# A change to a kernel

A Trainium2 kernel in raw Bass. Each change is traced through the code before it is run; then its result is given, and at the end why.

## The inputs

From the reference program:

~~~python
D_MODEL = 1024
BATCH = 1
SEQ = 1024
DEPTH = 1
GRID_W = 64
CTX_LEN = 256
D_MIX = D_MODEL
D_MLSTM = D_MIX // 2
D_CONV = D_MIX - D_MLSTM
M_HEADS = 4
V_DIM = D_MLSTM // M_HEADS
QK_DIM = V_DIM // 2
D_QK = M_HEADS * QK_DIM
N_GATES = 4 * M_HEADS
CHUNK = 128
CONV_WIDTH = 31
N_EXPERTS = 64
TOP_K = 8
D_EXPERT = D_MODEL // 4
D_SHARED = D_EXPERT
ROUTE_SCALE = 2.5
EXPERT_BLOCK = 128
EPS = 1e-6
IN_SPLITS = (D_QK, 2 * D_QK, 2 * D_QK + D_MLSTM, 2 * D_QK + 2 * D_MLSTM,
             2 * D_QK + 2 * D_MLSTM + N_GATES, 2 * D_QK + 2 * D_MLSTM + N_GATES + D_CONV)
D_IN = 2 * D_QK + 2 * D_MLSTM + N_GATES + 2 * D_CONV
CHUNK_2 = 64
LEFT_CHUNKS = 8
BAND = LEFT_CHUNKS + 1
ATTN_HEADS = 8
HEAD_DIM = 64
D_ATTN = ATTN_HEADS * HEAD_DIM
MAX_REL = 256
REL_FUTURE = CHUNK_2 - 1
N_REL = REL_FUTURE + MAX_REL + 1
D_SSM = D_MODEL // 2
SSM_GROUP = 16
SSM_GROUPS = D_SSM // SSM_GROUP
SSM_STATE = 64
STEP_MIN = 0.001
STEP_MAX = 0.1
N_BRANCH = 2
N_GROUPS = 4
TOP_K_2 = 2
def setup_inputs(seed=0):
    out = dict(first_inputs(seed))
    for name, value in second_inputs(seed + 1).items():
        if name != "x":
            out[name + "_2"] = value
    return out
def setup_inputs(seed=0):
    import zlib
    import numpy as np
    out = dict(_drawn_inputs(seed))
    spreads = {}
    factors = {'conv_ln_b': 2.819,
     'mix_norm_gain_2': 3.657,
     'b_gate_2': 8.0,
     'q_gain_2': 8.0,
     'k_gain_2': 5.985,
     'rel_bias_2': 5.44,
     'ssm_lambda_re_2': 64.0,
     'ssm_log_step_2': 18.887,
     'ssm_b_re_2': 31.728,
     'ssm_b_im_2': 24.624,
     'ssm_c_re_2': 28.848,
     'ssm_c_im_2': 24.952,
     'b_glu_2': 23.275,
     'group_bias_2': 46.705,
     'expert_bias_2': 33.413,
     'ssm_lambda_im_2': 6.289,
     'ffn_norm_gain_2': 4.721}
    for name, (base, spread) in spreads.items():
        noise = np.random.default_rng([zlib.crc32(name.encode()), seed]).standard_normal(out[name].shape)
        drawn = base * np.exp(spread * noise) if base else spread * noise
        out[name] = jnp.asarray(drawn.astype(out[name].dtype))
    for name, factor in factors.items():
        out[name] = (out[name] * factor).astype(out[name].dtype)
    return out
~~~

## The kernel

This version passes the check below. Parts that the changes do not touch are left out, as marked.

~~~python
import math
from contextlib import ExitStack
import concourse.bass as bass
from concourse import mybir
F32 = mybir.dt.float32
F32R = mybir.dt.float32r
I32 = mybir.dt.int32
ACT = mybir.ActivationFunctionType
ALU = mybir.AluOpType
AX_X = mybir.AxisListType.X
P = 128
D = 1024
KD = D // P
# ... lines 14 to 43 left out
    def link(self, eng, ins):
        self.then(ins)
        self.wait(eng)
# ... lines 47 to 51 left out
    sb = lambda name, shape, dt=F32: nc.alloc_sbuf_tensor(name, shape, dt)
    s.psum = nc.alloc_psum_tensor("psum", [P, 8 * 512], F32)
    s.bank = [s.psum[:, i * 512:(i + 1) * 512] for i in range(8)]
    s.ident = sb("ident", [P, P])
# ... lines 56 to 72 left out
    s.act_c = Chain(nc, "act_own")
# ... lines 74 to 90 left out
def stage_condition(s):
    nc, A = s.nc, s.A
    with nc.sbuf_tensor("v1", [P, P], F32) as v1, nc.sbuf_tensor("v2", [18, P], F32) as v2, \
            nc.sbuf_tensor("v3", [TAPS * KC, P], F32) as v3, \
            nc.sbuf_tensor("wada", [P, 2, KD, D], F32) as wada, \
            nc.sbuf_tensor("c_part", [P, 2, D], F32) as part:
# ... lines 97 to 200 left out
class LaterSections:
    TILES, KH = 8, KD // 2
    def __init__(self, s, at, slots, part, gain_row):
        self.s, self.at, self.slots, self.part, self.gain_row = s, at, slots, part, gain_row
# ... lines 205 to 226 left out
    def multiply(self, dve, q):
        s, c = self.s, self.s.dve_c
        j, kh = divmod(q, 2)
        dve.wait_ge(self.ada_in[q % 2], 16 * (q // 2 + 1))
        if kh == 0 and j >= 2:
            dve.wait_ge(self.tile_done, self.at[j - 2] + 1)
        to = self.part[:, j % 2, :]
        for k in range(self.KH):
            w, scale = self.slots[q % 2][:, k, :], s.cond[:, kh * self.KH + k, 0:1]
            if kh == 0 and k == 0:
                c.link(dve, dve.tensor_scalar(to, w, scale, None, ALU.mult))
            else:
                c.link(dve, dve.scalar_tensor_tensor(to, w, scale, to, ALU.mult, ALU.add))
        dve.sem_inc(self.ada_used, 1)
# ... lines 241 to 265 left out
def stage_norm(s, name, src, n_tiles, dst, gain, shift, loaded=None, rows_to=None, sums=None, keep=None):
    nc = s.nc
    G = min(4, n_tiles)
    with nc.sbuf_tensor(f"{name}_sq", [P, 2, D], F32) as sq, \
            nc.sbuf_tensor(f"{name}_xn", [P, n_tiles, D], F32) as xn, \
            nc.sbuf_tensor(f"{name}_ss", [P, n_tiles], F32) as ss, \
            nc.sbuf_tensor(f"{name}_rs", [P, n_tiles], F32) as rs:
        summed, inverted, rooted = sem(s, f"{name}_summed"), sem(s, f"{name}_inverted"), sem(s, f"{name}_rooted")
        normed, turned, moved_a, moved_v = (sem(s, f"{name}_{x}") for x in ("normed", "turned", "moved_a", "moved_v"))
# ... lines 275 to 334 left out
def stage_norm_rows(s, name, dst, gain, shift, rows_to, keep):
    nc = s.nc
    G = 4
    with nc.sbuf_tensor(f"{name}_xn", [P, NT, D], F32) as xn, nc.sbuf_tensor(f"{name}_gain", [P, D], F32) as gain_row, \
            nc.sbuf_tensor(f"{name}_shift", [P, D], F32) as shift_row, \
            nc.sbuf_tensor(f"{name}_ss", [P, NT], F32) as ss, nc.sbuf_tensor(f"{name}_rs", [P, NT], F32) as rs:
        inverted, rooted, spread = sem(s, f"{name}_inverted"), sem(s, f"{name}_rooted"), sem(s, f"{name}_spread")
        scaled, normed_v, normed_p = (sem(s, f"{name}_{x}") for x in ("scaled", "normed_v", "normed_p"))
        turned, moved_a, moved_v, kept, src_kept, shift_set = (sem(s, f"{name}_{x}") for x in ("turned", "moved_a", "moved_v", "kept", "src_kept", "shift_set"))
# ... lines 344 to 351 left out
        with nc.Block() as block:
# ... lines 353 to 362 left out
            def _(act):
                act.wait_ge(inverted, 1)
                act.activation(rs[:, :], ss[:, :], ACT.Sqrt).then_inc(rooted, 1)
                if shift:
                    act.wait_ge(spread, 2)
                    act.activation(whole(shift_row[:, :]), split(s.psum[:, 1024:2048]), ACT.Copy).then_inc(shift_set, 1)
                for i in range(1, KD * NT // G, 2):
                    g, k = divmod(i, KD)
                    act.wait_ge(turned, i + 1)
                    act.activation(dst[:, k, g * G * P:(g + 1) * G * P], s.bank[i % 8][:, 0:G * P], ACT.Copy).then_inc(moved_a, 1)
# ... lines 373 to 381 left out
            def _(dve):
# ... lines 383 to 399 left out
                for i in range(0, KD * NT // G, 2):
                    g, k = divmod(i, KD)
                    dve.wait_ge(turned, i + 1)
                    dve.tensor_copy(dst[:, k, g * G * P:(g + 1) * G * P], s.bank[i % 8][:, 0:G * P]).then_inc(moved_v, 1)
            @block.tensor
            def _(pe):
# ... lines 406 to 410 left out
                for i in range(KD * NT // G):
# ... lines 412 to 420 left out
                    last.then_inc(turned, 1)
# ... lines 422 to 427 left out
    for j, before in reversed(list(enumerate((8, 10, 12, 14, 16, 18, 42, 45)))):
        plan.insert(before, ("ada", j, 0))
    return plan
def stage_project(s):
# ... lines 432 to 441 left out
    with nc.sbuf_tensor("w_ring", [P, 2, KD, 512], F32) as ring:
# ... lines 443 to 449 left out
        with nc.Block() as block, nc.sbuf_tensor("b_gt", [P, 2, N_GT], F32) as b_gt, \
                nc.sbuf_tensor("w_gt", [P, KD, N_GT], F32) as w_gt, \
                nc.sbuf_tensor("ada_slot", [P, KD // 2, 512], F32) as slot, nc.sbuf_tensor("ada_part", [P, 2, 512], F32) as part, \
# ... lines 453 to 513 left out
            def _(dve):
# ... lines 515 to 518 left out
                for i, (kind, a, n) in enumerate(plan):
# ... lines 520 to 534 left out
                    elif kind == "v":
                        moved = dve.tensor_tensor(s.v_aug[:, a, :, 0:DV], bank[:, :].rearrange("p (h v) -> p h v", h=H1),
                                                  b_v.rearrange("p (h v) -> p h v", h=H1), ALU.add)
                    elif kind == "gt":
                        moved = dve.tensor_tensor(s.gates[:, a, :], bank[:, 0:N_GT], b_gt[:, 0, :], ALU.add)
# ... lines 540 to 545 left out
                    else:
# ... lines 547 to 551 left out
                        moved = dve.scalar_tensor_tensor(to, bank[:, :].rearrange("p (r w) -> p r w", w=GRID), bias,
# ... lines 553 to 557 left out
            def _(act):
                n_sig = 0
                for i, (kind, a, n) in enumerate(plan):
# ... lines 561 to 567 left out
                    if kind == "kt":
                        act.activation(s.k_tok[:, a, :], bank[:, 0:2 * P], ACT.Copy).then_inc(moved_a, 1)
# ... lines 570 to 587 left out
def stage_gates(s):
    nc = s.nc
    V = {n: nc.sbuf_tensor(f"g_{n}", [P, STEPS, 2, H1], F32) for n in ("LI", "FG", "AB", "MN", "BT", "TOT", "CM", "MT", "tmp", "tmp2")}
    with ExitStack() as ctx:
# ... lines 592 to 598 left out
        with nc.Block() as block:
            @block.vector
            def _(dve):
# ... lines 602 to 613 left out
                dve.tensor_tensor(flat(V["FG"]), flat(V["MN"]), flat(V["AB"]), ALU.subtract).then_inc(lf_ready, 1)
# ... lines 615 to 620 left out
                dve.tensor_tensor(flat(s.E), flat(V["LI"]), flat(V["BT"]), ALU.subtract).then_inc(e_ready, 1)
# ... lines 622 to 656 left out
            def _(pe):
# ... lines 658 to 663 left out
                pe.transpose(s.bank[3][0:NCOL, 0:P], flat(s.E), s.ident[:, :]).then_inc(e_turned, 1)
                pe.wait_ge(scans_ready, 2)
                pe.transpose(s.bank[4][:, 0:NCOL], ET[:, 1, :], s.ident[0:NCOL, 0:NCOL])
                pe.transpose(s.bank[4][:, P:P + NCOL], ET[:, 2, :], s.ident[0:NCOL, 0:NCOL]).then_inc(scans_turned, 1)
                pe.wait_ge(mt_ready, 1)
                pe.transpose(s.bank[5][0:NCOL, 0:P], flat(V["tmp"]), s.ident[:, :]).then_inc(mt_turned, 1)
            @block.gpsimd
            def _(pool):
                pool.wait_ge(e_ready, 1)
                pool.partition_all_reduce(flat(s.EM), flat(s.E), P, bass.bass_isa.ReduceOp.max).then_inc(e_max, 1)
# ... lines 674 to 676 left out
    sb = lambda name, shape: s.mixer.enter_context(nc.sbuf_tensor(name, shape, F32))
# ... lines 678 to 694 left out
    s.E, s.EM, s.MX, s.EI, s.EN, s.WS, s.EA = (sb(n, [P, STEPS, 2, H1]) for n in ("E", "EM", "MX", "EI", "EN", "WS", "EA"))
# ... lines 696 to 865 left out
def stage_mix(s):
    nc, A = s.nc, s.A
    N = 512
    with nc.sbuf_tensor("sqh", [P, NT, D_V], F32) as sqh, nc.sbuf_tensor("norm_g", [P, D_V], F32) as norm_g, \
# ... lines 870 to 872 left out
        h_ready, turned, moved_v, moved_a = (sem(s, f"x_{x}") for x in ("h_ready", "turned", "moved_v", "moved_a"))
        mean_done, centred, squared, var_done, y_inv, y_root, y_ready = (sem(s, f"x_{x}") for x in ("mean_done", "centred", "squared", "var_done", "y_inv", "y_root", "y_ready"))
        with nc.Block() as block:
# ... lines 876 to 885 left out
            def _(pe):
# ... lines 887 to 897 left out
                for i in range(2 * H1):
# ... lines 899 to 905 left out
                    last.then_inc(turned, 1)
            @block.vector
            def _(dve):
# ... lines 909 to 935 left out
                for i in range(0, 2 * H1, 2):
                    g, k = divmod(i, H1)
                    dve.wait_ge(turned, i + 1)
                    dve.tensor_copy(s.hT[:, k, g * N:(g + 1) * N], s.bank[4 + i % 4][:, :]).then_inc(moved_v, 1)
            @block.scalar
            def _(act):
# ... lines 942 to 949 left out
                for i in range(1, 2 * H1, 2):
                    g, k = divmod(i, H1)
                    act.wait_ge(turned, i + 1)
                    act.activation(s.hT[:, k, g * N:(g + 1) * N], s.bank[4 + i % 4][:, :], ACT.Copy).then_inc(moved_a, 1)
# ... lines 954 to 959 left out
class Post:
    def __init__(self, s, name, y, post, stack, loaded=None, x_back=None):
# ... lines 962 to 964 left out
        self.ss = stack.enter_context(s.nc.sbuf_tensor(f"{name}_pss", [P, NT], F32))
# ... lines 966 to 968 left out
    def scalar(self, act, t):
        one = self.ss[:, t:t + 1]
        act.activation(self.sq[:, 0, :], self.y[:, t % self.slots, :], ACT.Square, accum_out=one).then_inc(self.summed, 1)
        act.wait_ge(self.inverted, t + 1)
        act.activation(one, one, ACT.Sqrt).then_inc(self.rooted, 1)
# ... lines 974 to 986 left out
    def vector(self, dve, t):
        one = self.ss[:, t:t + 1]
        dve.wait_ge(self.summed, t + 1)
        self.s.dve_c.link(dve, dve.tensor_scalar(one, one, 1.0 / D, EPS, ALU.mult, ALU.add))
        dve.reciprocal(one, one).then_inc(self.inverted, 1)
        dve.wait_ge(self.rooted, t + 1)
        y = self.y[:, t % self.slots, :]
        dve.scalar_tensor_tensor(y, y, one, self.gain, ALU.mult, ALU.mult).then_inc(self.scaled, 1)
# ... lines 995 to 999 left out
def stage_out(s, name, src_T, src_low, w_src, post, x_src=None, bias_src=None, src_high=None):
    nc = s.nc
    with ExitStack() as stack:
        sb = lambda n, shape: stack.enter_context(nc.sbuf_tensor(f"{name}_{n}", shape, F32))
# ... lines 1004 to 1017 left out
        R = lambda ap: ap.bitcast(F32R)
        inline = Post(s, name, y, post, stack, (x_in, 16 * NT)) if post is not None else None
        def src_part(eng, k):
            eng.wait_ge(src_cut, k + 1)
            eng.tensor_tensor(R(src_low[:, k, :]), src_T[:, k, :], src_high[:, k, :], ALU.subtract).then_inc(src_ready[k % 2], 1)
        with nc.Block() as block:
# ... lines 1024 to 1051 left out
            def _(act):
                for k in range(KD):
                    act.activation(R(src_high[:, k, :]), src_T[:, k, :], ACT.Copy).then_inc(src_cut, 1)
                    if k % 2 == 1:
                        act.wait_ge(w_in[k // 2], 16)
                        act.activation(R(w_high[:, k - 1:k + 1, :]), w[:, k - 1:k + 1, :], ACT.Copy).then_inc(w_cut, 1)
# ... lines 1058 to 1076 left out
            def _(dve):
                for k in range(0, KD, 2):
                    src_part(dve, k)
                    dve.wait_ge(w_cut, k // 2 + 1)
                    dve.tensor_tensor(R(w_low[:, k:k + 2, :]), w[:, k:k + 2, :], w_high[:, k:k + 2, :], ALU.subtract).then_inc(w_ready, 1)
# ... lines 1082 to 1098 left out
class Moe:
    def __init__(self, s, name, E, K, F):
        self.name, self.E, self.K, self.F = name, E, K, F
        self.NB = T * K // P + E
# ... lines 1103 to 1120 left out
    def load(self, sp, e, r):
        w_gate, w_up, w_down = self.sources
        for part, src in ((self.GATE, w_gate), (self.UP, w_up)):
            sp.dma_start(self.raw[r][:, part], src[bass.ds(e, 1), :, :].rearrange("o (p k) f -> p (o k f)", p=P)).then_inc(self.w_in[r], 16)
        sp.dma_start(self.raw[r][:, self.DOWN].rearrange("p (k d) -> p k d", d=D),
                     w_down[bass.ds(e, 1), :, :].rearrange("o (k p) d -> p (o k) d", p=P)).then_inc(self.w_in[r], 16)
def stage_route1(s, mo, gate, mask, shared):
    nc, A = s.nc, s.A
    E = mo.E
    with nc.sbuf_tensor("w_router", [P, KD, E], F32) as w, nc.sbuf_tensor("b_router", [P, E], F32) as b, \
            nc.sbuf_tensor("score", [P, NT, E], F32) as score, nc.sbuf_tensor("biased", [P, NT, E], F32) as biased, \
            nc.sbuf_tensor("rest", [P, NT, E], F32) as rest, nc.sbuf_tensor("top", [P, NT, 8], F32) as top, \
            nc.sbuf_tensor("wsum", [P, NT], F32) as wsum:
        w_in, logits_done, scored = sem(s, "r_w_in"), sem(s, "r_logits_done"), sem(s, "r_scored")
        with nc.Block() as block:
            @block.sync
            def _(sp):
                sp.dma_start(w[:, :, :], A["w_router"][0].rearrange("(p k) e -> p k e", p=P)).then_inc(w_in, 16)
                sp.dma_start(b[:, :], A["b_router"][0:1, :].to_broadcast([P, E])).then_inc(w_in, 16)
                shared.load(sp)
            @block.tensor
            def _(pe):
                pe.wait_ge(w_in, 32)
                for t in range(NT):
                    for k in range(KD):
                        last = pe.matmul(s.bank[0][:, t * E:(t + 1) * E], s.hT[:, k, t * P:(t + 1) * P], w[:, k, :],
# ... lines 1147 to 1149 left out
            def _(act):
                act.wait_ge(logits_done, 1)
                act.activation(score[:, :, :], s.bank[0][:, :].rearrange("p (t e) -> p t e", e=E), ACT.Sigmoid).then_inc(scored, 1)
# ... lines 1153 to 1169 left out
def stage_dispatch(s, mo, gate, mask, start, idx_g, idx_s, row_w, side=None):
    nc = s.nc
    E, K, NB, name = mo.E, mo.K, mo.NB, mo.name
    with nc.sbuf_tensor(f"{name}_key", [P, NT, E], F32) as key, nc.sbuf_tensor(f"{name}_blocks", [P, E], F32) as blocks, \
            nc.sbuf_tensor(f"{name}_before", [P, NT + 1, E], F32) as before, nc.sbuf_tensor(f"{name}_ends", [P, E + 1], F32) as ends, \
            nc.sbuf_tensor(f"{name}_base", [P, E], F32) as base, nc.sbuf_tensor(f"{name}_keys", [P, NT, 8], F32) as keys, \
            nc.sbuf_tensor(f"{name}_dest", [P, NT, K], I32) as dest, nc.sbuf_tensor(f"{name}_pair", [P, NT, K, 3], F32) as pair, \
            nc.sbuf_tensor(f"{name}_hit", [P, E], F32) as hit, nc.sbuf_tensor(f"{name}_tok_i", [P, NT], I32) as tok_i, \
# ... lines 1178 to 1180 left out
        scattered, read_back, turned, iotas = (sem(s, f"{name}_{x}") for x in ("scattered", "read_back", "tab_turned", "iotas"))
        with nc.Block() as block:
# ... lines 1183 to 1194 left out
            def _(sp):
# ... lines 1196 to 1200 left out
                if side:
                    side.store(sp)
# ... lines 1203 to 1206 left out
            def _(pe):
                pe.matmul(s.bank[0][:, 0:NT * E], s.tri_le[:, :], mask[:, :, :].rearrange("p t e -> p (t e)"), start=True, stop=True)
                pe.matmul(s.bank[1][:, 0:NT * E], s.ones[:, :], mask[:, :, :].rearrange("p t e -> p (t e)"), start=True, stop=True).then_inc(ranks_done, 1)
                if side:
                    side.tensor(pe)
                pe.wait_ge(read_back, 16)
                for c in range(3):
                    last = pe.transpose(s.bank[2][:, c * P:c * P + NB], back[0:NB, :, c], s.ident[0:NB, 0:NB])
                last.then_inc(turned, 1)
            @block.scalar
            def _(act):
                if side:
                    side.scalar(act)
            @block.vector
            def _(dve):
# ... lines 1222 to 1234 left out
                c.link(dve, dve.tensor_copy(before[:, 1:NT + 1, :], s.bank[1][:, 0:NT * E].rearrange("p (t e) -> p t e", t=NT)))
# ... lines 1236 to 1239 left out
                c.link(dve, dve.tensor_tensor_scan(ends[:, 1:E + 1], s.ones[:, 0:E], blocks[:, :], 0.0, ALU.mult, ALU.add))
                c.then(dve.tensor_copy(start[:, :], ends[:, :]))
                c.link(dve, dve.tensor_scalar(base[:, :], ends[:, 0:E], float(P), None, ALU.mult))
                tiles = [P, NT, E]
                c.link(dve, dve.tensor_tensor(before[:, 0:NT, :], before[:, 0:NT, :], base[:, :].rearrange("p (o e) -> p o e", o=1).to_broadcast(tiles), ALU.add))
                c.link(dve, dve.tensor_tensor(key[:, :, :], s.bank[0][:, 0:NT * E].rearrange("p (t e) -> p t e", t=NT), before[:, 0:NT, :], ALU.add))
                c.link(dve, dve.tensor_tensor(key[:, :, :], key[:, :, :], mask[:, :, :], ALU.mult))
                for t in range(NT):
                    c.link(dve, dve.max(keys[:, t, :], key[:, t, :]))
                    c.then(dve.tensor_scalar(dest[:, t, :], keys[:, t, 0:K], -1.0, None, ALU.add))
                    for k in range(K):
# ... lines 1251 to 1256 stand in the diff
                c.then(dve.memset(idx_g[:, NB:NB + 2], T))
                c.then(dve.tensor_copy(idx_g[:, 0:NB], s.bank[2][:, 0:NB]))
                c.then(dve.tensor_copy(idx_s[:, 1:NB + 1], s.bank[2][:, P:P + NB]))
                c.then(dve.memset(row_w[:, 0:1], 0.0))
                c.then(dve.tensor_copy(row_w[:, 1:NB + 1], s.bank[2][:, 2 * P:2 * P + NB]))
                c.wait(dve)
def stage_experts(s, mo, start, idx_g, idx_s, row_w):
    nc = s.nc
    E, F, NB, name = mo.E, mo.F, mo.NB, mo.name
    KF = F // P
    R = lambda ap: ap.bitcast(F32R)
    with ExitStack() as stack:
        sb = lambda n, shape, dt=F32: stack.enter_context(nc.sbuf_tensor(f"{name}_{n}", shape, dt))
        for r in range(2, mo.RAW):
            mo.add_slot(s, r)
        raw, low, w_in = mo.raw, mo.low, mo.w_in
# ... lines 1273 to 1279 stand in the diff
        gu_done, silu_ready, hid_ready, hid_turned = (sem(s, f"{name}_{x}") for x in ("gu_done", "silu_ready", "hid_ready", "hid_turned"))
        hh_ready, hl_ready, down_done, y_ready, added = (sem(s, f"{name}_{x}") for x in ("hh_ready", "hl_ready", "down_done", "y_ready", "added"))
        w_high, w_low = sem(s, f"{name}_w_high"), sem(s, f"{name}_w_low")
# ... lines 1283 to 1302 stand in the diff
                for e in range(2, mo.RAW):
                    mo.load(sp, e, e)
                with sp.Fori(1, E // 4) as ep:
                    for b in range(4):
                        sp.wait_ge(down_done, first_block(sp, 4 * ep + b - 3) + HEAD)
                        mo.load(sp, 4 * ep + b, b)
            @block.gpsimd
            def _(pool):
                def gather(g):
# ... lines 1312 to 1314 left out
                    pool.indirect_dma_start(xg[:, :], None, mo.rows, bass.IndirectOffsetOnAxis(ap=ig_now[:, 0:1], axis=0),
                                            bounds_check=T - 1, oob_is_err=False).then_inc(gathered, 16)
# ... lines 1317 to 1319 left out
                    pool.wait_ge(is_set, g + 1)
                    pool.wait_ge(y_ready, g + 1)
                    pool.sem_inc(y_seen, 1)
                    pool.indirect_dma_start(mo.acc, bass.IndirectOffsetOnAxis(ap=is_now[:, 0:1], axis=0), y_blk[:, :], None,
                                            compute_op=ALU.add).then_inc(added, 16)
                def one(g):
                    scatter(g)
# ... lines 1327 to 1336 stand in the diff
                gather(0)
                pool.wait_ge(y_zero, 1)
                pool.dma_start(mo.acc[T:T + P, :], y_blk[:, :]).then_inc(added, 16)
                pool.wait_ge(turned, 2)
                pool.wait_ge(gathered, 16)
                gather(1)
                experts(pool, expert)
                end = first_block(pool, E)
                scatter(end)
                pool.wait_ge(gathered, 16 * (end + 2))
                pool.wait_ge(added, 16 * (end + 2))
            @block.tensor
# ... lines 1349 to 1435 stand in the diff
                experts(act, expert)
                weigh(first_block(act, E))
            @block.vector
            def _(dve):
                def cut(e, r):
                    for i, part in enumerate(PARTS):
                        dve.wait_ge(w_high, 3 * e + i + 1)
                        dve.tensor_tensor(R(low[r][:, part]), raw[r][:, part], high[r % mo.HIGH][:, part], ALU.subtract).then_inc(w_low, 1)
                def take(g, i):
# ... lines 1445 to 1469 stand in the diff
                take(0, 1)
# ... lines 1471 to 1476 stand in the diff
        self.ws, self.wsd = tensor("ws", [P, 2, KD, F1]), tensor("wsd", [P, self.KF, D])
        self.silu, self.hid, self.y = tensor("sh_silu", [P, 2, 512]), tensor("sh_hid", [P, self.KF, T]), tensor("sh_y", [P, self.Y, D])
        self.w_in, self.gu_done, self.silu_ready, self.hid_ready, self.down_done, self.moved = (
            sem(s, f"sh_{x}") for x in ("w_in", "gu_done", "silu_ready", "hid_ready", "down_done", "moved"))
        self.stored = [sem(s, f"sh_stored{i}") for i in range(self.Y)]
    def load(self, sp):
        A = self.s.A
        for i, n in enumerate(("ws_gate", "ws_up")):
# ... lines 1485 to 1493 left out
    def tensor(self, pe):
        s, KF = self.s, self.KF
        pe.wait_ge(self.w_in, 48)
        for i in range(2 * KF):
            n, f = divmod(i, KF)
            if i >= 2:
                pe.wait_ge(self.hid_ready, i - 1)
            for g in range(2):
# ... lines 1502 to 1504 left out
                last.then_inc(self.gu_done, 1)
        for i in range(2 * NT):
            t, n = divmod(i, 2)
            if t % 4 == 0:
                pe.wait_ge(self.hid_ready, KF * (t // 4 + 1))
            if i >= 2:
                pe.wait_ge(self.moved, i - 1)
            for f in range(KF):
                last = pe.matmul(s.bank[6 + i % 2], self.hid[:, f, t * P:(t + 1) * P], self.wsd[:, f, n * 512:(n + 1) * 512],
                                 start=(f == 0), stop=(f == KF - 1))
            last.then_inc(self.down_done, 1)
    def scalar(self, act):
        for i in range(2 * self.KF):
            act.wait_ge(self.gu_done, 2 * i + 1)
# ... lines 1519 to 1531 stand in the diff
            if t >= self.Y:
                dve.wait_ge(self.stored[t % self.Y], 16 * (t // self.Y))
            dve.tensor_copy(self.y[:, t % self.Y, n * 512:(n + 1) * 512], self.s.bank[6 + i % 2]).then_inc(self.moved, 1)
def ffn1(s):
    nc, A = s.nc, s.A
    mo = Moe(s, "moe1", E1, TOP1, F1)
    gain, shift = (lambda k: s.mod[:, 3, k, 0:1]), (lambda k: s.mod[:, 2, k, 0:1])
    x_kept = nc.dram_tensor("x1_kept", (T, D), F32, kind="Internal").ap()
    stage_norm_rows(s, "norm_f", s.hT, gain, shift, mo.rows, x_kept)
    with ExitStack() as tables:
        tab = lambda name, shape, dt: tables.enter_context(nc.sbuf_tensor(name, shape, dt))
        start = tab("start1", [P, mo.E + 1], I32)
# ... lines 1544 to 1546 left out
        with ExitStack() as routing:
            gate, mask = (routing.enter_context(nc.sbuf_tensor(n, [P, NT, mo.E], F32)) for n in ("gate1", "mask1"))
# ... lines 1549 to 1585 left out
N_REL = FUTURE + MAX_REL + 1
REXT = P - 1 + KEYS
GRP, SG, SP_ = 32, 16, 64
GG = GRP // 2
# ... lines 1590 to 1595 left out
class RelativeBias:
    LO = P - 1 - FUTURE
    def __init__(self, s, stack):
# ... lines 1599 to 1601 left out
        self.row = stack.enter_context(s.nc.sbuf_tensor("rext", [H2, REXT + 1], F32))
# ... lines 1603 to 1613 left out
    def extend(self, dve):
        row, lo, hi = self.row, self.LO, self.LO + N_REL
        dve.wait_ge(self.rel_in, 16)
        dve.tensor_copy(row[:, 0:lo], row[:, lo:lo + 1].to_broadcast([H2, lo])).then_inc(self.ext_ready, 1)
        dve.tensor_copy(row[:, hi:REXT + 1], row[:, hi - 1:hi].to_broadcast([H2, REXT + 1 - hi])).then_inc(self.ext_ready, 1)
# ... lines 1619 to 1622 left out
class SsmParameters:
# ... lines 1624 to 1626 left out
        sb = lambda name, shape: stack.enter_context(s.nc.sbuf_tensor(name, shape, F32))
# ... lines 1628 to 1644 left out
    def sub(self, dve, o, a, b):
        self.s.dve_c.link(dve, dve.tensor_tensor(o, a, b, ALU.subtract))
# ... lines 1647 to 1655 left out
    def load(self, sp):
# ... lines 1657 to 1660 left out
        for r, n in enumerate(("ssm_b_re_2", "ssm_b_im_2")):
            sp.dma_start(self.B[:, r, :, :], A[n][0].rearrange("(g two) p c -> (two p) g c", two=2)).then_inc(self.b_in, 16)
        for r, n in enumerate(("ssm_c_re_2", "ssm_c_im_2")):
# ... lines 1664 to 1667 left out
    def tensor(self, pe):
        pe.wait_ge(self.spread, 1)
        pe.wait_ge(self.ins, 48)
        for i in range(3):
            last = pe.transpose(self.s.bank[4][:, i * GG:(i + 1) * GG], self.lam[:, i, :], self.s.ident[0:GG, 0:GG])
        last.then_inc(self.lam_turned, 1)
        pe.wait_ge(self.c_in, 16 * 2 * GG)
        for i in range(4):
            last = pe.transpose(self.s.bank[5][:, i * P:(i + 1) * P], self.X[:, i, :], self.s.ident[:, :])
        last.then_inc(self.c_turned, 1)
    def exponent(self, act):
        c = self.s.act_c
# ... lines 1680 to 1709 left out
        for part in TWO_PI:
# ... lines 1711 to 1755 left out
def stage_qkv(s, qT, kT, v_tok, q_tok, k_tok, bias, ssm):
# ... lines 1757 to 1759 left out
    with nc.sbuf_tensor("w2_ring", [P, 2, KD, 512], F32) as ring, nc.sbuf_tensor("qk_ss", [P, 2, NT * H2], F32) as ss:
        w_ready = [sem(s, f"a_w{i}") for i in range(3)]
        done, copied_v, copied_a, squared, inverted, rooted = (sem(s, f"a_{x}") for x in ("done", "copied_v", "copied_a", "squared", "inverted", "rooted"))
        normed, turned, moved_v, moved_a = (sem(s, f"a_{x}") for x in ("normed", "turned", "moved_v", "moved_a"))
        sq = (qT, kT)
        flat = lambda x: x[:, :, :].rearrange("p a b -> p (a b)")
        with nc.Block() as block:
# ... lines 1767 to 1777 left out
            def _(pe):
# ... lines 1779 to 1790 left out
                for i in range(16):
# ... lines 1792 to 1798 left out
                    last.then_inc(turned, 1)
# ... lines 1800 to 1806 left out
            def _(dve):
# ... lines 1808 to 1832 left out
                for i in range(0, 16, 2):
                    g, m, n = i // 8, (i % 8) // 2, i % 2
                    dve.wait_ge(turned, i + 1)
# ... lines 1836 to 1838 left out
            def _(act):
                def copies(g):
                    for t in range(1, NT, 2):
                        act.wait_ge(done, g * NT + t + 1)
                        act.activation(toks[g][:, t, :], s.bank[(g * NT + t) % 4], ACT.Copy).then_inc(copied_a, 1)
# ... lines 1844 to 1852 left out
                act.activation(s.gain_q[:, :], s.vec2[:, 16:17], ACT.Copy, scale=HD ** -0.5).then_inc(s.gain_q_set, 1)
                act.wait_ge(s.gain_q_set, 1)
                for i in range(1, 16, 2):
                    g, m, n = i // 8, (i % 8) // 2, i % 2
                    act.wait_ge(turned, i + 1)
                    act.activation((qT, kT)[g][:, m, n * 512:(n + 1) * 512], s.bank[4 + i % 4], ACT.Copy,
                                   scale=s.gain_q[:, :] if g == 0 else s.vec2[:, 17:18]).then_inc(moved_a, 1)
def stage_attention(s, qT, kT, v_tok, bias, y_tok, yT):
# ... lines 1861 to 1863 left out
    with nc.sbuf_tensor("lg", [P, 2, KEYS], F32) as lg, nc.sbuf_tensor("pr", [P, 2, KEYS], F32) as pr, \
            nc.sbuf_tensor("prT", [P, 2, KEYS], F32) as prT, nc.sbuf_tensor("mx", [P, 2, 4], F32) as mx:
        scored, biased, maxed, exped, turned, moved, attended, taken = (sem(s, f"t_{x}") for x in ("scored", "biased", "maxed", "exped", "turned", "moved", "attended", "taken"))
# ... lines 1867 to 1870 left out
        with nc.Block() as block:
            @block.tensor
            def _(pe):
# ... lines 1874 to 1886 left out
                for u, (i, h) in enumerate(units):
# ... lines 1888 to 1893 left out
                    last.then_inc(turned, 1)
# ... lines 1895 to 1939 left out
            def _(act):
                def exp(u):
                    n, _ = span(units[u][0])
                    act.wait_ge(maxed, u + 1)
                    if u >= 2:
                        act.wait_ge(turned, u - 1)
# ... lines 1946 to 1949 left out
                for u, (i, h) in enumerate(units):
                    n, _ = span(i)
                    act.wait_ge(turned, u + 1)
                    if u >= 2:
                        act.wait_ge(attended, u - 1)
                    act.activation(prT[:, u % 2, 0:n], s.psum[:, 2048:2048 + n], ACT.Copy).then_inc(moved, 1)
# ... lines 1956 to 1961 left out
        sb = lambda name, shape: ctx.enter_context(nc.sbuf_tensor(name, shape, F32))
# ... lines 1963 to 1974 left out
def stage_ssm_tables(s, t):
    nc, A = s.nc, s.A
    V, WT, TM, EC, ES, MG, dskip = t["V"], t["WT"], t["TM"], t["EC"], t["ES"], t["MG"], t["dskip"]
    with ExitStack() as ctx:
        sb = lambda name, shape: ctx.enter_context(nc.sbuf_tensor(name, shape, F32))
# ... lines 1980 to 1989 left out
        with nc.Block() as block:
# ... lines 1991 to 2035 left out
            def _(act):
                for i in range(8):
                    act.wait_ge(k_done, i + 1)
                    act.activation(K16[:, groups_of(i), :], s.bank[i][0:SG, :].rearrange("p (g n) -> p g n", g=4), ACT.Copy).then_inc(k_moved, 1)
                for i in range(8):
                    act.wait_ge(w_turned, i + 1)
                    act.activation(WT[:, :, :].rearrange("p a n -> p (a n)")[:, i * 512:(i + 1) * 512], s.bank[i], ACT.Copy).then_inc(w_moved, 1)
            @block.vector
            def _(dve):
# ... lines 2045 to 2054 left out
                while n < NCH:
                    part = lambda i: tmp[i][:, 0:GG * n].rearrange("p (g c) -> p g c", g=GG)
# ... lines 2057 to 2065 left out
def stage_ssm(s, t, yT):
    nc, A = s.nc, s.A
    V, WT, TM, EC, ES, MG, R, SP, dskip = (t[n] for n in ("V", "WT", "TM", "EC", "ES", "MG", "R", "SP", "dskip"))
# ... lines 2069 to 2079 left out
    with nc.Block() as block:
# ... lines 2081 to 2141 left out
        def _(dve):
# ... lines 2143 to 2150 left out
            for i in range(8):
# ... lines 2152 to 2159 left out
                dve.tensor_tensor(R[:, 1, gs, :], t0, t1, ALU.subtract).then_inc(rotated, 1)
# ... lines 2161 to 2203 left out
        sb = lambda name, shape: ctx.enter_context(nc.sbuf_tensor(name, shape, F32))
# ... lines 2205 to 2211 left out
        t["R"] = sb("ssm_R", [P, 2, GG, NCH])
        t["rot"] = sb("ssm_rot", [P, 512])
        stage_ssm(s, t, yT)
def stage_branches(s, yaT, ysT, mT):
    nc, A = s.nc, s.A
    with nc.sbuf_tensor("h_high", [P, KD, T], F32) as h_high, nc.sbuf_tensor("gw_high", [P, 2, KD, 2, P], F32) as w_high, \
            nc.sbuf_tensor("wb_ring", [P, 2, KD, P], F32) as wb, \
            nc.sbuf_tensor("branch_sig", [P, 2, 2, 512], F32) as sig, nc.sbuf_tensor("branch_tmp", [P, 2, 512], F32) as tmp:
# ... lines 2220 to 2226 left out
        R = lambda ap: ap.bitcast(F32R)
        with nc.Block() as block:
# ... lines 2229 to 2264 left out
            def _(act):
                def cut(m):
                    act.wait_ge(w_ready[m % 2], 48 * (m // 2 + 1))
                    if m >= 2:
                        act.wait_ge(merged, 2 * (m - 1))
                    act.activation(R(w_high[:, m % 2]), w[:, m % 2], ACT.Copy).then_inc(w_cut, 1)
                cut(0)
                for k in range(KD):
                    act.activation(R(h_high[:, k, :]), s.hT[:, k, :], ACT.Copy).then_inc(h_cut, 1)
# ... lines 2274 to 2285 left out
            def _(dve):
                c = s.dve_c
                def take_low(m):
                    dve.wait_ge(w_cut, m + 1)
                    dve.tensor_tensor(R(w_low[:, m % 2]), w[:, m % 2], w_high[:, m % 2], ALU.subtract).then_inc(w_low_ready, 1)
                take_low(0)
                for k in range(KD):
                    dve.wait_ge(h_cut, k + 1)
                    dve.tensor_tensor(R(s.hT_cut[:, k, :]), s.hT[:, k, :], h_high[:, k, :], ALU.subtract).then_inc(h_low_ready, 1)
# ... lines 2295 to 2305 left out
def stage_route2(s, mo, gate, mask):
    nc, A = s.nc, s.A
    NL = NG2 + E2
    with nc.sbuf_tensor("w_r2", [P, KD, NL], F32) as w, nc.sbuf_tensor("b_r2", [P, NL], F32) as b, \
# ... lines 2310 to 2315 left out
        one = lambda x, n: x.rearrange("p (t o) -> p t o", o=1).to_broadcast([P, NT, n])
# ... lines 2317 to 2446 left out
~~~

## The check

Each version is built for the chip and then run in the instruction-level simulator with its race detector on. The run must end, and the outputs must be finite and agree with the reference within bounds. A version can fail by a data race, a semaphore race, a deadlock, NaN or inf, wrong values, a read of memory that it has not written, or a refusal by the build. The simulator fills memory that was never written with NaN and refuses most reads of bytes that still belong to an earlier tile. The race detector takes semaphore waits and drains, with what follows from them, as order. Queue order serves between TensorE's matmuls and transposes, except in the row-tile case below; on another engine it does not order a compute instruction's write after an earlier compute instruction's read, whatever the distance. It also counts as data races, when nothing orders them, two engines on one PSUM bank and 32-partition quadrant, reads included; two matmuls from different row tiles of one tiling mode into one bank and quadrant; and two Pool instructions in which different Q7 cores both read or both write the same 16 partitions, the cores being counted from each operand's start partition. A wait on an engine's compute instruction covers its earlier compute instructions. Most reads of SBUF or PSUM bytes last written under another tensor's name are refused, padding included.

## Change 1, to the kernel above

~~~diff
--- before.py
+++ after.py
@@ -1251,6 +1251,8 @@
                         c.link(dve, dve.scalar_tensor_tensor(hit[:, :], key[:, t, :], keys[:, t, k:k + 1], gate[:, t, :],
                                                              ALU.is_equal, ALU.mult, accum_out=pair[:, t, k, 2:3]))
                     dve.sem_inc(keys_ready, 1)
+                    if side and t in side.AFTER:
+                        side.multiply(dve, side.AFTER.index(t))
                 if side:
                     side.vector(dve)
                 dve.wait_ge(turned, 1)
@@ -1273,7 +1275,7 @@
         high = [nc.alloc_sbuf_tensor_at(f"{name}_high{h}", [P, 6144], F32, offset=s.x_at + h * 6144 * 4) for h in range(mo.HIGH)]
         xg, y_blk = sb("xg", [P, D]), sb("y_blk", [P, D])
         xg_high, xg_low = sb("xg_high", [P, KD, P]), sb("xg_low", [P, KD, P])
-        silu, hid = sb("silu", [P, KF, P]), sb("hid", [P, KF, P])
+        silu, hid = sb("silu", [P, F]), sb("hid", [P, F])
         hid_high, hid_low = sb("hid_high", [P, KF, P]), sb("hid_low", [P, KF, P])
         ig_now, is_now = sb("ig_now", [P, 1], I32), sb("is_now", [P, 1], I32)
         gathered, turned, xh_ready, xl_ready = (sem(s, f"{name}_{x}") for x in ("gathered", "turned", "xh_ready", "xl_ready"))
@@ -1283,20 +1285,22 @@
         ig_set, is_set, blank, y_zero, by_zero = (sem(s, f"{name}_{x}") for x in ("ig_set", "is_set", "blank", "y_zero", "by_zero"))
         ig_seen, y_seen, w_seen = (sem(s, f"{name}_{x}") for x in ("ig_seen", "y_seen", "w_seen"))
         HEAD = 1
-        bgu, bh, bx = s.bank[0:2], s.bank[2:4], s.bank[4:6]
+        bgu, bh, bx = s.bank[0], s.bank[2], s.bank[4:6]
         by = s.bank[6:8]
         both_y = s.psum[:, 6 * 512:8 * 512]
-        gate_up = lambda t, k, f: t[:, 0:4096].rearrange("p (u k f) -> p u k f", u=2, k=KD)[:, :, k, f * P:(f + 1) * P]
+        gate_up = lambda t, k: t[:, 0:4096].rearrange("p (u k f) -> p u k f", u=2, k=KD)[:, :, k, :]
         down = lambda t, f, n: t[:, 4096 + f * D + n * 512:4096 + f * D + (n + 1) * 512]
         PARTS = (mo.GATE, mo.UP, mo.DOWN)
         def first_block(eng, e):
             return eng.value_load(start[0:1, bass.ds(e, 1)], min_val=0, max_val=NB)
         def experts(eng, one):
             with eng.Fori(0, E // 4 - 1) as ep:
+                end = None
                 for b in range(4):
-                    one(4 * ep + b, b, ep, False)
+                    end = one(4 * ep + b, b, ep, False, end)
+            end = None
             for b in range(4):
-                one(E - 4 + b, b, E // 4 - 1, b == 3)
+                end = one(E - 4 + b, b, E // 4 - 1, b == 3, end)
         with nc.Block() as block:
             @block.sync
             def _(sp):
@@ -1327,10 +1331,12 @@
                     pool.wait_ge(turned, 2 * (g + 2))
                     pool.wait_ge(gathered, 16 * (g + 2))
                     gather(g + 2)
-                def expert(e, b, ep, last):
-                    lo, hi = first_block(pool, e), first_block(pool, e + 1)
+                def expert(e, b, ep, last, lo):
+                    lo = first_block(pool, e) if lo is None else lo
+                    hi = first_block(pool, e + 1)
                     with pool.Fori(lo, hi) as g:
                         one(g)
+                    return hi
                 pool.memset(xg[:, :], 0.0).then_inc(blank, 1)
                 pool.memset(y_blk[:, :], 0.0).then_inc(y_zero, 1)
                 pool.wait_ge(blank, 1)
@@ -1349,87 +1355,91 @@
             def _(pe):
                 for counter in (gu_done, down_done):
                     pe.sem_inc(counter, HEAD)
-                def turn(g):
-                    pe.wait_ge(gathered, 16 * (g + 1))
-                    for k in range(KD):
-                        last = pe.transpose(bx[k // 4][:, (k % 4) * P:(k % 4 + 1) * P], xg[:, k * P:(k + 1) * P], s.ident[:, :])
-                        if k % 4 == 3:
-                            last.then_inc(turned, 1)
-                def turn_hidden(g, f):
-                    pe.wait_ge(hid_ready, 2 * g + f + 1)
-                    pe.transpose(bh[f][:, 0:P], hid[:, f, :], s.ident[:, :]).then_inc(hid_turned, 1)
+                def turn(k):
+                    last = pe.transpose(bx[k // 4][:, (k % 4) * P:(k % 4 + 1) * P], xg[:, k * P:(k + 1) * P], s.ident[:, :])
+                    if k % 4 == 3:
+                        last.then_inc(turned, 1)
                 def one(g, r, h, e):
                     w_hi, w_lo = high[h], low[r]
                     pe.wait_ge(xh_ready, 2 * (g + 1))
                     pe.wait_ge(xl_ready, 2 * (g + 1))
+                    to = bgu.rearrange("p (u f) -> p u f", u=2)
+                    for k in range(KD):
+                        x_hi, x_lo = R(xg_high[:, k, :]), R(xg_low[:, k, :])
+                        pe.matmul(to, x_hi, R(gate_up(w_hi, k)), start=(k == 0), stop=False)
+                        pe.matmul(to, x_hi, R(gate_up(w_lo, k)), start=False, stop=False)
+                        last = pe.matmul(to, x_lo, R(gate_up(w_hi, k)), start=False, stop=(k == KD - 1))
+                    last.then_inc(gu_done, 1)
+                    pe.wait_ge(gathered, 16 * (g + 2))
+                    for k in range(6):
+                        turn(k)
+                    pe.wait_ge(hid_ready, g + 1)
                     for f in range(KF):
-                        to = bgu[f][:, 0:2 * P].rearrange("p (u f) -> p u f", u=2)
-                        for k in range(KD):
-                            x_hi, x_lo = R(xg_high[:, k, :]), R(xg_low[:, k, :])
-                            pe.matmul(to, x_hi, R(gate_up(w_hi, k, f)), start=(k == 0), stop=False)
-                            pe.matmul(to, x_hi, R(gate_up(w_lo, k, f)), start=False, stop=False)
-                            last = pe.matmul(to, x_lo, R(gate_up(w_hi, k, f)), start=False, stop=(k == KD - 1))
-                        last.then_inc(gu_done, 1)
-                    turn_hidden(g, 0)
-                    turn(g + 1)
-                    turn_hidden(g, 1)
+                        last = pe.transpose(bh[:, f * P:(f + 1) * P], hid[:, f * P:(f + 1) * P], s.ident[:, :])
+                    last.then_inc(hid_turned, 1)
+                    for k in range(6, KD):
+                        turn(k)
                     pe.wait_ge(y_ready, g + 1)
                     pe.wait_ge(w_low, 3 * e + 3)
+                    pe.wait_ge(hh_ready, g + 1)
                     for f in range(KF):
-                        pe.wait_ge(hh_ready, 2 * g + f + 1)
-                        pe.wait_ge(hl_ready, 2 * g + f + 1)
                         for n in range(2):
-                            h_hi, h_lo = R(hid_high[:, f, :]), R(hid_low[:, f, :])
-                            pe.matmul(by[n][:, :], h_hi, R(down(w_hi, f, n)), start=(f == 0), stop=False)
-                            pe.matmul(by[n][:, :], h_hi, R(down(w_lo, f, n)), start=False, stop=False)
-                            last = pe.matmul(by[n][:, :], h_lo, R(down(w_hi, f, n)), start=False, stop=(f == KF - 1))
+                            pe.matmul(by[n][:, :], R(hid_high[:, f, :]), R(down(w_hi, f, n)), start=(f == 0), stop=False)
+                            pe.matmul(by[n][:, :], R(hid_high[:, f, :]), R(down(w_lo, f, n)), start=False, stop=False)
+                    pe.wait_ge(hl_ready, g + 1)
+                    for f in range(KF):
+                        for n in range(2):
+                            last = pe.matmul(by[n][:, :], R(hid_low[:, f, :]), R(down(w_hi, f, n)), start=False, stop=(f == KF - 1))
                     last.then_inc(down_done, 1)
-                def expert(e, b, ep, last):
-                    lo, hi = first_block(pe, e), first_block(pe, e + 1)
+                def expert(e, b, ep, last, lo):
+                    lo = first_block(pe, e) if lo is None else lo
+                    hi = first_block(pe, e + 1)
                     pe.wait_ge(w_low, 3 * e + 2)
                     pe.sem_inc(w_seen, 1)
                     with pe.Fori(lo, hi) as g:
                         one(g, b, b % mo.HIGH, e)
+                    return hi
+                pe.wait_ge(gathered, 16)
+                for k in range(KD):
+                    turn(k)
+                experts(pe, expert)
                 turn(0)
                 experts(pe, expert)
             @block.scalar
             def _(act):
-                def cut(e, r, ep, lo):
+                def cut(e, r, ep, parts):
                     act.wait_ge(w_in[r], 16 * mo.N_LOAD * (ep + 1))
-                    for i, part in enumerate(PARTS):
-                        if lo is not None and i == 0:
-                            act.wait_ge(gu_done, 2 * lo + HEAD)
-                        if lo is not None and i == 2:
-                            act.wait_ge(down_done, lo + HEAD)
+                    for part in parts:
                         act.activation(R(high[r % mo.HIGH][:, part]), raw[r][:, part], ACT.Copy).then_inc(w_high, 1)
                 def take(g, i):
                     act.wait_ge(turned, 2 * g + i + 1)
                     act.activation(R(xg_high[:, 4 * i:4 * i + 4, :]), bx[i].rearrange("p (k n) -> p k n", k=4), ACT.Copy).then_inc(xh_ready, 1)
-                def take_hidden(g, f):
-                    act.wait_ge(hid_turned, 2 * g + f + 1)
-                    act.activation(R(hid_high[:, f, :]), bh[f][:, 0:P], ACT.Copy).then_inc(hh_ready, 1)
                 def weigh(g):
                     act.wait_ge(down_done, g + HEAD)
                     act.wait_ge(added, 16 * (g + 1))
                     act.activation(y_blk[:, :], both_y, ACT.Copy, scale=row_w[:, bass.ds(g, 1)]).then_inc(y_ready, 1)
                 def one(g):
-                    act.wait_ge(gu_done, 2 * g + 1 + HEAD)
-                    act.activation(silu[:, 0, :], bgu[0][:, 0:P], ACT.Silu).then_inc(silu_ready, 1)
                     weigh(g)
-                    act.wait_ge(gu_done, 2 * g + 2 + HEAD)
-                    act.activation(silu[:, 1, :], bgu[1][:, 0:P], ACT.Silu).then_inc(silu_ready, 1)
-                    take_hidden(g, 0)
+                    act.wait_ge(gu_done, g + 1 + HEAD)
+                    act.activation(silu[:, :], bgu[:, 0:F], ACT.Silu).then_inc(silu_ready, 1)
                     take(g + 1, 0)
-                    take_hidden(g, 1)
+                    act.wait_ge(hid_turned, g + 1)
+                    act.activation(R(hid_high[:, :, :]), bh[:, 0:F].rearrange("p (k n) -> p k n", k=KF), ACT.Copy).then_inc(hh_ready, 1)
                     take(g + 1, 1)
-                def expert(e, b, ep, last):
-                    lo, hi = first_block(act, e), first_block(act, e + 1)
+                def expert(e, b, ep, last, lo):
+                    r, er = (b + 1) % 4, ep + (b == 3)
                     if not last:
-                        cut(e + 1, (b + 1) % 4, ep + (b == 3), lo)
+                        cut(e + 1, r, er, PARTS[0:2])
+                    lo = first_block(act, e) if lo is None else lo
+                    if not last:
+                        act.wait_ge(down_done, lo + HEAD)
+                        cut(e + 1, r, er, PARTS[2:3])
+                    hi = first_block(act, e + 1)
                     with act.Fori(lo, hi) as g:
                         one(g)
-                s.act_c.link(act, act.activation(silu[:, 0, :], s.ident[:, :], ACT.Silu))
-                cut(0, 0, 0, None)
+                    return hi
+                s.act_c.link(act, act.activation(silu[:, 0:P], s.ident[:, :], ACT.Silu))
+                cut(0, 0, 0, PARTS)
                 take(0, 0)
                 take(0, 1)
                 act.wait_ge(by_zero, 1)
@@ -1445,25 +1455,21 @@
                     dve.wait_ge(xh_ready, 2 * g + i + 1)
                     k = slice(4 * i, 4 * i + 4)
                     dve.tensor_tensor(R(xg_low[:, k, :]), bx[i].rearrange("p (k n) -> p k n", k=4), xg_high[:, k, :], ALU.subtract).then_inc(xl_ready, 1)
-                def take_hidden(g, f):
-                    dve.wait_ge(hh_ready, 2 * g + f + 1)
-                    dve.tensor_tensor(R(hid_low[:, f, :]), bh[f][:, 0:P], hid_high[:, f, :], ALU.subtract).then_inc(hl_ready, 1)
-                def multiply(g, f):
-                    dve.wait_ge(silu_ready, 2 * g + f + 1)
-                    dve.tensor_tensor(hid[:, f, :], bgu[f][:, P:2 * P], silu[:, f, :], ALU.mult).then_inc(hid_ready, 1)
                 def one(g):
-                    multiply(g, 0)
-                    multiply(g, 1)
-                    take_hidden(g, 0)
+                    dve.wait_ge(silu_ready, g + 1)
+                    dve.tensor_tensor(hid[:, :], bgu[:, F:2 * F], silu[:, :], ALU.mult).then_inc(hid_ready, 1)
                     take(g + 1, 0)
-                    take_hidden(g, 1)
+                    dve.wait_ge(hh_ready, g + 1)
+                    dve.tensor_tensor(R(hid_low[:, :, :]), bh[:, 0:F].rearrange("p (k n) -> p k n", k=KF), hid_high[:, :, :], ALU.subtract).then_inc(hl_ready, 1)
                     take(g + 1, 1)
-                def expert(e, b, ep, last):
-                    lo, hi = first_block(dve, e), first_block(dve, e + 1)
+                def expert(e, b, ep, last, lo):
                     if not last:
                         cut(e + 1, (b + 1) % 4)
+                    lo = first_block(dve, e) if lo is None else lo
+                    hi = first_block(dve, e + 1)
                     with dve.Fori(lo, hi) as g:
                         one(g)
+                    return hi
                 dve.memset(both_y, 0.0).then_inc(by_zero, 1)
                 cut(0, 0)
                 take(0, 0)
@@ -1471,6 +1477,7 @@
                 experts(dve, expert)
 class Shared:
     KF, Y = F1 // P, 4
+    AFTER = (2, 4, 5, 6)
     def __init__(self, s, mo, buffers):
         tensor = lambda n, shape: buffers.enter_context(s.nc.sbuf_tensor(n, shape, F32))
         self.s, self.mo = s, mo
@@ -1519,13 +1526,13 @@
             if i >= 2:
                 act.wait_ge(self.hid_ready, i - 1)
             act.activation(self.silu[:, i % 2, :], self.s.bank[2 + 2 * (i % 2)], ACT.Silu).then_inc(self.silu_ready, 1)
+    def multiply(self, dve, i):
+        n, f = divmod(i, self.KF)
+        dve.wait_ge(self.gu_done, 2 * i + 2)
+        dve.wait_ge(self.silu_ready, i + 1)
+        dve.tensor_tensor(self.hid[:, f, n * 512:(n + 1) * 512], self.s.bank[3 + 2 * (i % 2)], self.silu[:, i % 2, :],
+                          ALU.mult).then_inc(self.hid_ready, 1)
     def vector(self, dve):
-        for i in range(2 * self.KF):
-            n, f = divmod(i, self.KF)
-            dve.wait_ge(self.gu_done, 2 * i + 2)
-            dve.wait_ge(self.silu_ready, i + 1)
-            dve.tensor_tensor(self.hid[:, f, n * 512:(n + 1) * 512], self.s.bank[3 + 2 * (i % 2)], self.silu[:, i % 2, :],
-                              ALU.mult).then_inc(self.hid_ready, 1)
         for i in range(2 * NT):
             t, n = divmod(i, 2)
             dve.wait_ge(self.down_done, i + 1)
~~~

### Trace

1. Hunks, in order.
 - Dispatch: inside the `t` loop, `side.multiply(dve, side.AFTER.index(t))` runs (banks 3 and 5, `sh_hid`).
 - Expert buffers: `silu`, `hid` become `[P, F]`.
 - Names: `bgu` is bank 0, `bh` is bank 2, `bx` stays banks 4 and 5, `by` banks 6 and 7. `gate_up` gives all F columns. `experts` hands `end` from one expert to the next.
 - Pool: `expert` returns `hi`.
 - PE: `turn(k)` is one transpose, one `gu_done`, `hid_turned`, `hh_ready` and `hl_ready` count per block. A prologue and `experts(pe, expert)` are added above the retained `turn(0)` and `experts(pe, expert)`.
 - ACT: `cut` takes parts, `one` is reordered, and the `gu_done` wait before a cut is dropped.
 - DVE: single multiply and single `hid_low` cut, with the weight cut before the value loads.
 - Shared: `AFTER = (2, 4, 5, 6)`, and `multiply` split out of `vector`.

2. Shared multiply. `AFTER` has four entries and the removed loop ran `2 * KF` = 4 times, F1 being 256. Trip 0 runs at t=2 and waits `gu_done` 2 and `silu_ready` 1; trip 3 runs at t=6 and waits 8 and 4. Could DVE stall PE? PE enters `side.tensor` after the rank matmuls and only then waits `read_back`. Its gate/up trip i waits `hid_ready` i-1, which earlier multiplies give. ACT trip i waits the same count. `keys_ready` is raised before each multiply, so the scatters of tile t itself are not held by it. All four multiplies precede `side.vector`. This closes.

3. Shapes. `to` is bank 0 as `[P, 2, 256]`, 512 fp32 columns and exactly one bank. `gate_up(w_hi, k)` is `[P, 2, 256]`, matching. The first matmul has k=0 and `start=True`; the Trainium skill's PSUM page says that clears the bits of the bank, and only one group lives there. Transposes of `hid` fill columns 0:128 and 128:256 of bank 2. For `by`, the f=0 high product starts each bank and the last f=1 low product stops it. Legal.

4. ACT without the `gu_done` wait. `cut(e + 1)` overwrites the gate/up part of the `high` slot that expert e-1 used, if `HIGH` is 2 (its line is left out). Blocks of e-1 are below `lo`. ACT's `one(g)` waits `gu_done, g + 1 + HEAD`, and the head start supplies 1, so count g+2 means block g is done. At g = lo-1 this is lo+1, so gate/up reads are over. The down part waits `down_done, lo + HEAD`. Closed for experts with blocks.

5. One block, g=0, then a middle g=5. PE sends `gu_done` 2; ACT `weigh(0)` waits `down_done` 1 (head) and `added` 16, then does Silu. DVE multiplies bank 0 after `silu_ready` 1. PE waits `gathered` 32, turns k=0..5 (bank 4 full, half of bank 5), waits `hid_ready` 1 and writes bank 2. ACT takes bank 4 at `turned` 3, waits `hid_turned` 1 and copies bank 2; DVE subtracts from bank 2 after `hh_ready` 1. PE's last two turns raise `turned` to 4. At g=5 PE waits `xh_ready` 12 and `xl_ready` 12; the second half of each take follows the engine's reads of bank 0, so bank 0 is free. `hid_high` for block 5 is written after `weigh(5)`, which waits `down_done` 6, that is block 4's down matmuls. Buffers close within one pass.

6. Pool in one pass. `one(g)` waits `turned` 2(g+2), raised by PE in block g, before `gather(g + 2)` overwrites `xg`. Within `one`, PE waits `gathered` 16(g+2) before turning. Each reader of `xg` has its own wait.

7. End of PE's block. The new side reads `pe.wait_ge(gathered, 16)`, eight `turn(k)`, `experts(pe, expert)`, then still the context lines `turn(0)` and `experts(pe, expert)`. Is this a second whole pass? Both context lines are on the after side, and `turn` now takes k, so yes: one stray transpose of `xg[:, 0:128]` into bank 4, then all blocks again. No other engine has a second pass.

8. Does the second pass block? Let N be the block total. The first pass leaves `xh_ready` and `xl_ready` heading to 2(N+1), `hid_ready`, `hh_ready` and `hl_ready` at N, `w_low` at 3E, and `gathered` heading to 16(N+2). Second-pass waits for g=0..N-1 are at most those counts, since no clear is printed. So it is not held, and hence not a deadlock on the printed lines.

9. Order of the stray `turn(0)`. In block N-1 PE raises `turned` to 2(N+1). Pool, in `one(N - 1)`, waits for that and for `gathered` 16(N+1), then issues `gather(N + 1)`, a DMA write to all of `xg`. PE meanwhile runs the down matmuls, whose waits are `y_ready` N, `w_low` 3E, `hh_ready` N and `hl_ready` N; none depends on that gather. `turn(0)` reads `xg` next with no wait on `gathered` 16(N+2). The DMA write and the transpose read are unordered whatever the timing.

10. More of the same. `turn(0)` also writes bank 4, while nothing makes PE wait for ACT's `take(N, 0)` or DVE's. DVE's take precedes `hl_ready` N, which PE waited for, and ACT's precedes `hh_ready` N, so bank 4 closes. `take(N, 1)` does not: it writes `xg_high[:, 4:8]` and `xg_low[:, 4:8]` after those signals, while second-pass g=0 waits only `xh_ready` 2 and `xl_ready` 2 before reading them. Likewise `weigh(N)` reads banks 6 and 7 and raises `y_ready` N+1, but PE's second pass waits only `y_ready` g+1, at most N, before its `start=True` matmuls there. That is an unordered TensorE write against a ScalarE read, on one bank and quadrant.

11. Semaphores. Extra increments of `turned`, `gu_done` and `down_done` come from PE alone, in order after the first pass's, so each consumer's threshold is still met by the first-pass increment. No semaphore race shows.

12. Weighing. The shared multiply and the merged expert loop hold. The retained `turn(0)` and second `experts(pe, expert)` are certain faults on every schedule: first the `xg` read against `gather(N + 1)`, then `xg_high`/`xg_low`, then banks 6 and 7. These arise in the first MoE, before any output is compared. The forecast is a data race.

Verdict before the run: it fails with a data race (chance of passing: 2 in 100).

### Result

The version failed with a data race.

~~~text
RaceCondition: Single-core race (core 0)
READ(moe1_xg) without proper synchronization with prior op WRITE(moe1_xg) that updates moe1_gathered to 1552, but this READ only waited on moe1_gathered >= 1536 since its last clear or decrement (64 increments before that are not counted). The prior op is SDMA packets on SWDGE queue 0 (qPoolDynamic) engines 0,1,2,3,4,5,6,7,8,9,10,11,12,13,14,15 (#278 on engine 0).
Prior Instruction I-7023 :  PL DMACopy out=[dt.float32@moe1_xg_set:[[1024, 128], [1, 1024]]] in=[dt.float32@moe1_rows_set:[[1024, 1024], [1, 1024]], dt.int32@moe1_ig_now_set:[[1, 128], [1, 1]], R[Pool_val_1023_7021]] queue=qPoolDynamic mode=Copy oob_is_err=False cce_op=AluOpType.bypass single_packet=False ant_dge_precooked=False  update:S[moe1_gathered]+=16
Current Instruction I-7789 :  PE Matmult out=[dt.float32@psum_set+2048:[[4096, 128], [1, 128]]] in=[dt.float32@ident_set:[[128, 128], [1, 128]], dt.float32@moe1_xg_set:[[1024, 128], [1, 128]]] start_tensor_calc=True stop_tensor_calc=True is_transpose=True tile_size=(128, 128) tile_position=(0, 0) 
~~~

## Trying a fix

Step 9 found it, from the duplicate lines of step 7. With N = 95, I-7023 is `gather(96)`, bringing `moe1_gathered` to 1552; PE's I-7789, the stray `turn(0)` into bank 4, has waited only for 1536. The repair must remove the stray transpose and second pass.

~~~diff
--- before.py
+++ after.py
@@ -1404,6 +1404,4 @@
                     turn(k)
                 experts(pe, expert)
-                turn(0)
-                experts(pe, expert)
             @block.scalar
             def _(act):
~~~

PE then ends after block N-1, so the read of `xg` after `gather(N + 1)`, the reads of `xg_high[:, 4:8]` and the writes to banks 6 and 7 against `weigh(N)` all vanish. Every wait counts on first-pass increments, so none is starved. The run reached the end of PE's first pass in the first MoE; the second MoE and the dropped `gu_done` wait before a cut remain the risk, and both recount as ordered. Chance of passing: 92 in 100.

The patched version passed the check.

The pass confirms that the surplus lines were the fault and that the waits left in PE's single pass suffice on this input; the patched version was not run on a chip. The patch cures the fault: the transpose and the second pass, which no other engine matches, are gone. It gives up no overlap and no part of the change, whose prologue and pass with one transpose per `turn(k)` stay.

## Why change 1 failed

The rule is that a read of a DMA's destination must be ordered on one side of that DMA: before its issue, or after its completion, here by PE's own wait for the full count or through another engine's. The Trainium skill's DMA page says that only the full count shows the data has landed. PE's remaining waits, on `y_ready`, `w_low`, `hh_ready` and `hl_ready`, do not follow from the last gather.

Before the change each `turn(g)` began with its own `pe.wait_ge(gathered, 16 * (g + 1))`. The change moved that wait out to the callers, and the kept `turn(0)` has none. The old wait of `turn(0)`, for a count of 16, would not have covered `gather(96)` either: the fault is the surplus call.

On a chip, nothing in the printed code uses the block that this transpose reads. The second pass is the danger: its `start=True` matmuls into banks 6 and 7 are unordered with `weigh(95)`, and the PSUM page makes an overlap a `PSUM_COLLISION` with wrong reads. Whether the timing overlaps is not run.

The trace in hindsight. Steps 7 and 9 decided it, and both hold. One clause is false: step 10 says that nothing makes PE wait for `take(N, 0)` on ACT or DVE, while its next sentence rightly shows that the waits on `hh_ready` N and `hl_ready` N cover both.

Step 4 rested on an unseen `HIGH` and closed only "for experts with blocks". The patched version keeps that code, so the checker accepts it on this input. Steps 2, 3, 5 and 6 are supported by the same pass. The faults of step 10, on `xg_high`/`xg_low` and banks 6 and 7, were not reached by the report; they come from the second pass, which the patched version lacks.

To carry over. When a diff inserts a new call sequence just above context lines that make the same calls, read the after side as a whole, count how often each engine runs the sequence, and check that each surplus read or write is ordered against the last access to that buffer by a DMA or another engine.
